# Ordering of constant set-up, value-projection stage and next-tile load in the first mixer tile

A Trainium2 kernel in raw Bass for eight cores, reviewed for correctness before it was run.

## The reference

~~~python
import jax, jax.numpy as jnp
from jax import lax
import numpy as np
D_MODEL = 1024
BATCH = 8
SEQ = 8192
DEPTH = 2
CHUNK = 64
GMLP_BLOCK = 128
A_HEADS = 4
A_HEAD_DIM = 128
D_A = A_HEADS * A_HEAD_DIM
B_GROUPS = 4
D_B = 512
CONV_WIDTH = 3
D_FF = 2816
N_BRANCH = 2
D_IN = 2 * D_A + 3 * D_B + N_BRANCH * D_MODEL
RMS_EPS = 1e-6
LN_EPS = 1e-5
kernel_name = "hybrid_gmlp_shortconv_gated_encoder"
def rms_norm(x, g):
    xf = x.astype(jnp.float32)
    y = xf * lax.rsqrt(jnp.mean(xf * xf, axis=-1, keepdims=True) + RMS_EPS)
    return (y * g.astype(jnp.float32)).astype(x.dtype)
def layer_norm(x, g, b):
    xf = x.astype(jnp.float32)
    mu = jnp.mean(xf, axis=-1, keepdims=True)
    var = jnp.mean(jnp.square(xf - mu), axis=-1, keepdims=True)
    y = (xf - mu) * lax.rsqrt(var + LN_EPS)
    return (y * g.astype(jnp.float32) + b.astype(jnp.float32)).astype(x.dtype)
def causal_dwconv(x, w):
    k, c = w.shape
    return lax.conv_general_dilated(
        x, w[:, None, :].astype(x.dtype), window_strides=(1,), padding=[(k - 1, 0)],
        dimension_numbers=("NWC", "WIO", "NWC"), feature_group_count=c)
def spatial_mask():
    idx = jnp.arange(GMLP_BLOCK) // CHUNK
    return idx[None, :] <= idx[:, None]
def gmlp_branch(u, v, ln_g, ln_b, w_s, b_s, mask):
    bsz, s, _ = u.shape
    u = jax.nn.gelu(u)
    v = layer_norm(jax.nn.gelu(v), ln_g, ln_b)
    vb = v.reshape(bsz, s // GMLP_BLOCK, GMLP_BLOCK, A_HEADS, A_HEAD_DIM)
    w_m = jnp.where(mask[None], w_s, jnp.zeros((), w_s.dtype))
    f = jnp.einsum("hij,bnjhd->bnihd", w_m, vb) + b_s.T[None, None, :, :, None]
    return u * f.reshape(bsz, s, D_A)
def setup_inputs(seed: int = 0) -> dict:
    key = jax.random.key(seed)
    ks = jax.random.split(key, 20)
    n = jax.random.normal
    f32 = jnp.float32
    return {
        "x": n(ks[0], (BATCH, SEQ, D_MODEL), f32),
        "norm1_g": 1.0 + 0.02 * n(ks[1], (DEPTH, D_MODEL), f32),
        "w_in": n(ks[2], (DEPTH, D_MODEL, D_IN), f32) * D_MODEL ** -0.5,
        "b_gate": 0.02 * n(ks[3], (DEPTH, N_BRANCH * D_MODEL), f32),
        "gmlp_ln_g": 1.0 + 0.02 * n(ks[4], (DEPTH, D_A), f32),
        "gmlp_ln_b": 0.02 * n(ks[5], (DEPTH, D_A), f32),
        "w_spatial": n(ks[6], (DEPTH, A_HEADS, GMLP_BLOCK, GMLP_BLOCK), f32) * (0.5 * GMLP_BLOCK ** -0.5),
        "b_spatial": 1.0 + 0.02 * n(ks[7], (DEPTH, A_HEADS, GMLP_BLOCK), f32),
        "w_shortconv": n(ks[8], (DEPTH, CONV_WIDTH, D_B), f32) * CONV_WIDTH ** -0.5,
        "w_branch": n(ks[9], (DEPTH, N_BRANCH, D_A, D_MODEL), f32) * D_A ** -0.5,
        "w_out": n(ks[10], (DEPTH, D_MODEL, D_MODEL), f32) * D_MODEL ** -0.5,
        "norm2_g": 1.0 + 0.02 * n(ks[11], (DEPTH, D_MODEL), f32),
        "w_ffn_up": n(ks[12], (DEPTH, D_MODEL, 2 * D_FF), f32) * D_MODEL ** -0.5,
        "w_ffn_conv": n(ks[13], (DEPTH, CONV_WIDTH, D_FF), f32) * CONV_WIDTH ** -0.5,
        "b_ffn_conv": 0.02 * n(ks[14], (DEPTH, D_FF), f32),
        "w_ffn_down": n(ks[15], (DEPTH, D_FF, D_MODEL), f32) * D_FF ** -0.5,
        "final_g": 1.0 + 0.02 * n(ks[16], (D_MODEL,), f32),
    }
def reference(x, norm1_g, w_in, b_gate, gmlp_ln_g, gmlp_ln_b, w_spatial, b_spatial,
              w_shortconv, w_branch, w_out, norm2_g, w_ffn_up, w_ffn_conv, b_ffn_conv,
              w_ffn_down, final_g):
    mask = spatial_mask()
    cuts = [D_A, 2 * D_A, 2 * D_A + D_B, 2 * D_A + 2 * D_B, 2 * D_A + 3 * D_B,
            2 * D_A + 3 * D_B + D_MODEL]
    for l in range(DEPTH):
        h = rms_norm(x, norm1_g[l])
        z = h @ w_in[l]
        u, v, bg, cg, hb, ga, gb = jnp.split(z, cuts, axis=-1)
        y_a = gmlp_branch(u, v, gmlp_ln_g[l], gmlp_ln_b[l], w_spatial[l], b_spatial[l], mask)
        y_b = bg * causal_dwconv(cg * hb, w_shortconv[l])
        g_a = jax.nn.sigmoid(ga + b_gate[l, :D_MODEL])
        g_b = jax.nn.sigmoid(gb + b_gate[l, D_MODEL:])
        merged = g_a * (y_a @ w_branch[l, 0]) + g_b * (y_b @ w_branch[l, 1])
        x = x + merged @ w_out[l]
        h = rms_norm(x, norm2_g[l])
        up = h @ w_ffn_up[l]
        gate, val = up[..., :D_FF], up[..., D_FF:]
        gate = causal_dwconv(gate, w_ffn_conv[l]) + b_ffn_conv[l]
        x = x + (jax.nn.silu(gate) * val) @ w_ffn_down[l]
    return rms_norm(x, final_g)
~~~

## The kernel before

This version read memory that it had not written, or went out of bounds:

~~~text
RuntimeError: Attempt to read data for sbuf tensor wm_f_72 (id: 36) accessed memory that's potentially conflicting with
  - xs_56 (line 189, 
~~~

~~~python
import contextlib
import numpy as np
import concourse.bass as bass
import concourse.mybir as mybir
from concourse.bass_utils import run_bass_kernel_spmd
F32 = mybir.dt.float32
BF16 = mybir.dt.bfloat16
AF = mybir.ActivationFunctionType
ALU = mybir.AluOpType
D = 1024
DA = 512
DFF = 2816
DIN = 4608
DEPTH = 2
T = 512
NCH = 8
NFF = 22
NSCR = 5
NSQ = 3
NDN = 4
RMS_EPS = 1e-6
LN_EPS = 1e-5
LS = 136
O_N1G, O_BG, O_LNG, O_WSC, O_N2G, O_WFC, O_BFC = 0, 8, 24, 28, 40, 48, 114
O_FG = 2 * LS
NS = O_FG + 8
A_NAMES = ["G0", "G1", "G2", "G3", "G4", "G5", "G7", "PA0", "PB0", "G6", "G8", "PA1", "PB1", "WO0", "WO1"]
A_SIZE = [2048 if n[0] == "P" else 4096 for n in A_NAMES]
A_OFF = [sum(A_SIZE[:i]) for i in range(len(A_NAMES))]
A_TOT = sum(A_SIZE)
NUP = 11
UP_SZ = 4096
U_TOT = NUP * UP_SZ
DN_SZ = NFF * 128
D_TOT = NCH * DN_SZ
class Buf:
    __slots__ = ("name", "w", "rd", "rd_dma", "lo", "hi", "alias")
    def __init__(self, name, lo=0, hi=0):
        self.name = name
        self.w = None
        self.rd = {}
        self.rd_dma = []
        self.lo = lo
        self.hi = hi
        self.alias = None
class Op:
    __slots__ = ("eng", "fn", "deps", "sig", "need", "dma")
class Prog:
    ENGS = ("pe", "act", "dve", "pool", "sp")
    def __init__(self):
        self.q = {e: [] for e in self.ENGS}
        self.dma_cnt = {}
        self.last_dma = {}
        self.final = []
        self.placed = []
    def buf(self, name, lo=0, hi=0):
        b = Buf(name, lo, hi)
        if hi > lo:
            self.placed.append(b)
        return b
    def aliases(self, b):
        if b.alias is None:
            b.alias = [a for a in self.placed if a is not b and a.lo < b.hi and b.lo < a.hi]
        return b.alias
    def add(self, eng, fn, rd=(), wr=(), dma=None):
        op = Op()
        op.eng = eng
        op.fn = fn
        op.need = False
        op.dma = dma
        op.sig = None
        deps = []
        for b in rd:
            if b.w is not None:
                deps.append(b.w)
        for b in wr:
            if b.w is not None:
                deps.append(b.w)
            deps.extend(b.rd.values())
            deps.extend(b.rd_dma)
            for a in self.aliases(b):
                if a.w is not None:
                    deps.append(a.w)
                deps.extend(a.rd.values())
                deps.extend(a.rd_dma)
                a.w = None
                a.rd = {}
                a.rd_dma = []
        if dma is not None and dma in self.last_dma:
            deps.append(self.last_dma[dma])
        seen = set()
        dl = []
        for d in deps:
            if id(d) in seen:
                continue
            seen.add(id(d))
            if eng == "pe" and d.eng == "pe" and d.dma is None:
                continue
            dl.append(d)
            d.need = True
        op.deps = dl
        for b in wr:
            b.w = op
            b.rd = {}
            b.rd_dma = []
        for b in rd:
            if dma is not None:
                b.rd_dma.append(op)
            else:
                b.rd[eng] = op
        if dma is not None:
            self.dma_cnt[dma] = self.dma_cnt.get(dma, 0) + 16
            op.sig = (dma, self.dma_cnt[dma])
            op.need = True
            self.last_dma[dma] = op
        self.q[eng].append(op)
        return op
    def emit(self, block, sems):
        for e in ("pe", "act", "dve", "pool"):
            cnt = 0
            for op in self.q[e]:
                if op.dma is None and op.need:
                    cnt += 1
                    op.sig = (e, cnt)
        def run(e, eng):
            waited = {}
            for op in self.q[e]:
                need = {}
                for d in op.deps:
                    sname, val = d.sig
                    if val > need.get(sname, 0):
                        need[sname] = val
                for sname, val in need.items():
                    if waited.get(sname, 0) >= val:
                        continue
                    eng.wait_ge(sems[sname], val)
                    waited[sname] = val
                ins = op.fn(eng)
                if op.dma is not None:
                    ins.then_inc(sems[op.dma], 16)
                elif op.need:
                    ins.then_inc(sems[e], 1)
            for (fe, sname) in self.final:
                if fe == e:
                    eng.wait_ge(sems[sname], self.dma_cnt[sname])
        @block.tensor
        def _(t):
            run("pe", t)
        @block.scalar
        def _(s):
            run("act", s)
        @block.vector
        def _(v):
            run("dve", v)
        @block.gpsimd
        def _(g):
            run("pool", g)
        @block.sync
        def _(sp):
            run("sp", sp)
class Ring:
    def __init__(self, items):
        self.items = items
        self.i = 0
    def get(self):
        b, ap = self.items[self.i % len(self.items)]
        self.i += 1
        return b, ap
def build(S):
    NT = S // T
    nc = bass.Bass("TRN2", target_bir_lowering=False)
    P = Prog()
    x_d = nc.dram_tensor("x", [NT, 128, NCH * T], F32, kind="ExternalInput")
    o_d = nc.dram_tensor("out", [NT, 128, NCH * T], F32, kind="ExternalOutput")
    wa_d = nc.dram_tensor("w_mix", [DEPTH, 128, A_TOT], F32, kind="ExternalInput")
    wu_d = nc.dram_tensor("w_up", [DEPTH, 128, U_TOT], F32, kind="ExternalInput")
    wd_d = nc.dram_tensor("w_down", [DEPTH, 128, D_TOT], F32, kind="ExternalInput")
    sm_d = nc.dram_tensor("smalls", [128, NS], F32, kind="ExternalInput")
    wmt_d = nc.dram_tensor("wmt", [DEPTH * 4 * 128, 128], F32, kind="ExternalInput")
    lnb_d = nc.dram_tensor("lnb", [1, DEPTH * DA], F32, kind="ExternalInput")
    bsr_d = nc.dram_tensor("bsr", [1, DEPTH * DA], F32, kind="ExternalInput")
    dn_d = nc.dram_tensor("dnscratch", [DEPTH, NCH, 128, DN_SZ], BF16)
    xm_d = [nc.dram_tensor("xmid%d" % i, [NT, 128, NCH * T], F32) for i in range(3)]
    with contextlib.ExitStack() as es:
        arena = es.enter_context(nc.sbuf_tensor("arena", [128, 53140], F32))
        base = nc.sbuf_base - 53140 * 4
        cur = {"o": 0}
        def at(name, shape, dt, off):
            return nc.alloc_sbuf_tensor_at(name, [128] + list(shape), dt, offset=base + off)
        def take(name, shape, dt, nb, n=1):
            off = cur["o"]
            cur["o"] += -(-nb // 32) * 32
            return at(name, shape, dt, off), off
        Z = 106496 + 40992
        wA = at("wA", [A_TOT], BF16, 0)
        wU = at("wU", [U_TOT], BF16, 0)
        wD = at("wD", [NDN, DN_SZ], BF16, U_TOT * 2)
        o = A_TOT * 2
        vns = at("vns", [4, T], BF16, o)
        V_OFF = o
        o += 4096
        yas = at("yas", [4, T], BF16, o)
        YA_OFF = o
        o += 4096
        ybs = at("ybs", [4, T], BF16, o)
        YB_OFF = o
        o += 4096
        gu = at("gu", [4, T], F32, o)
        GU_OFF = o
        o += 8192
        gv = at("gv", [4, T], F32, o)
        mgs = at("mgs", [NCH, T], BF16, o)
        GV_OFF = o
        o += 8192
        hs1 = at("hs1", [NCH, T], BF16, o)
        HS1_OFF = o
        o += 8192
        PB_ST = (T + 2) * 4
        pbs = at("pbs", [2, T + 2], F32, o)
        PB_OFF = o
        o += 2 * PB_ST
        assert o <= Z, (o, Z)
        o = (U_TOT + NDN * DN_SZ) * 2
        acts = at("acts", [NFF, T], BF16, o)
        AC_OFF = o
        o += NFF * T * 2
        gbs = at("gbs", [3, T + 2], F32, o)
        GB_OFF = o
        o += 3 * PB_ST
        assert o <= Z
        cur["o"] = Z
        xs, X_OFF = take("xs", [2, NCH, T], F32, 2 * NCH * T * 4)
        hs0, HS0_OFF = take("hs0", [NCH, T], BF16, NCH * T * 2)
        scr, SC_OFF = take("scr", [NSCR, T], F32, NSCR * T * 4)
        sqs, SQ_OFF = take("sqs", [NSQ, T], BF16, NSQ * T * 2)
        rstd_sb, RS_OFF = take("rstd_sb", [T], F32, T * 4)
        sm, _ = take("sm", [NS], F32, NS * 4)
        wmt_b, _ = take("wmt_b", [DEPTH * 4, 128], BF16, DEPTH * 4 * 256)
        cst, _ = take("cst", [DEPTH * 4, 128], F32, DEPTH * 4 * 512)
        ones_b, _ = take("ones_b", [128], BF16, 256)
        halo_b, _ = take("halo_b", [4, 2], F32, 32)
        halo_g, _ = take("halo_g", [NFF, 2], F32, NFF * 8)
        stats, _ = take("stats", [4, 6], F32, 96)
        mv, _ = take("mv", [4, 2], F32, 32)
        sd4, _ = take("sd4", [4], F32, 16)
        rs4, _ = take("rs4", [4], F32, 16)
        nm4, _ = take("nm4", [4], F32, 16)
        assert cur["o"] <= 53140 * 4, cur["o"]
        wm_f = at("wm_f", [DEPTH * 4, 128], F32, X_OFF + 16384)
        lnb_bc = at("lnb_bc", [DEPTH * DA], F32, X_OFF + 16384 + 4096)
        bsr = at("bsr", [DEPTH * DA], F32, X_OFF + 16384 + 8192)
        ones_f = at("ones_f", [128], F32, X_OFF + 16384 + 12288)
        psb = [es.enter_context(nc.psum_tensor("ps%d" % i, [128, T], F32)) for i in range(8)]
        NW = 8
        sem_names = ["pe", "act", "dve", "pool"] + ["d_m%d" % i for i in range(4)] + \
                    ["d_w%d" % i for i in range(NW)] + ["d_n%d" % i for i in range(NDN)] + \
                    ["d_x%d%d" % (b, h) for b in range(2) for h in range(NCH)] + \
                    ["d_s%d%d" % (b, q) for b in range(2) for q in range(4)]
        sems = {n: es.enter_context(nc.semaphore(n)) for n in sem_names}
        block = es.enter_context(nc.Block())
        cnt = {"w": 0}
        B_const = P.buf("const")
        B_cst = P.buf("cst")
        B_x = [[P.buf("x%d_%d" % (b, c), X_OFF + b * 16384 + c * 2048, X_OFF + b * 16384 + (c + 1) * 2048)
                for c in range(NCH)] for b in range(2)]
        B_stg = P.buf("stg", X_OFF + 16384, X_OFF + 16384 + 12800)
        B_hs = [[P.buf("h%d_%d" % (j, c), off + c * 1024, off + (c + 1) * 1024) for c in range(NCH)]
                for j, off in ((0, HS0_OFF), (1, HS1_OFF))]
        hs = [hs0, hs1]
        B_gu = [P.buf("gu%d" % c, GU_OFF + c * 2048, GU_OFF + (c + 1) * 2048) for c in range(4)]
        B_gv = [P.buf("gv%d" % c, GV_OFF + c * 2048, GV_OFF + (c + 1) * 2048) for c in range(4)]
        B_mg = [P.buf("mg%d" % c, GV_OFF + c * 1024, GV_OFF + (c + 1) * 1024) for c in range(NCH)]
        B_vn = [P.buf("vn%d" % c, V_OFF + c * 1024, V_OFF + (c + 1) * 1024) for c in range(4)]
        B_ya = [P.buf("ya%d" % c, YA_OFF + c * 1024, YA_OFF + (c + 1) * 1024) for c in range(4)]
        B_yb = [P.buf("yb%d" % c, YB_OFF + c * 1024, YB_OFF + (c + 1) * 1024) for c in range(4)]
        B_act = [P.buf("ac%d" % c, AC_OFF + c * 1024, AC_OFF + (c + 1) * 1024) for c in range(NFF)]
        B_wa = [P.buf("wa%d" % i, 2 * A_OFF[i], 2 * (A_OFF[i] + A_SIZE[i])) for i in range(len(A_NAMES))]
        B_wu = [P.buf("wu%d" % i, 2 * i * UP_SZ, 2 * (i + 1) * UP_SZ) for i in range(NUP)]
        B_wd = [P.buf("wd%d" % i, 2 * (U_TOT + i * DN_SZ), 2 * (U_TOT + (i + 1) * DN_SZ)) for i in range(NDN)]
        B_dnd = [[P.buf("dnd%d_%d" % (l, c)) for c in range(NCH)] for l in range(DEPTH)]
        B_xm = [[[P.buf("xm%d_%d_%d" % (i, n, q)) for q in range(4)] for n in range(NT)] for i in range(3)]
        B_halo_b = [P.buf("hb%d" % i) for i in range(4)]
        B_halo_g = [P.buf("hg%d" % i) for i in range(NFF)]
        B_st = P.buf("stats")
        B_rstd = P.buf("rstd")
        R_ps = Ring([(P.buf("ps%d" % i), psb[i]) for i in range(7)])
        B_ss = P.buf("ss")
        ps_ss = psb[7]
        R_scr = Ring([(P.buf("scr%d" % i), scr[:, i, :]) for i in range(NSCR)])
        R_sq = Ring([(P.buf("sq%d" % i), sqs[:, i, :]) for i in range(NSQ)])
        def two(nm, t, off, n):
            return Ring([((P.buf("%s%d" % (nm, i), off + i * PB_ST + 8, off + (i + 1) * PB_ST),
                           P.buf("%sh%d" % (nm, i), off + i * PB_ST, off + i * PB_ST + 8)), t[:, i, :])
                         for i in range(n)])
        R_pb = two("pb", pbs, PB_OFF, 2)
        R_gb = two("gb", gbs, GB_OFF, 3)
        def smc(col):
            return sm[:, col:col + 1]
        def mm(out_ap, lhsT, rhs, start, stop, rd, wr):
            P.add("pe", lambda e: e.matmul(out_ap, lhsT=lhsT, rhs=rhs, start=start, stop=stop), rd=rd, wr=wr)
        def act_fn(out_ap, in_ap, func, rd, wr, scale=None, bias=None):
            kw = {}
            if scale is not None:
                kw["scale"] = scale
            if bias is not None:
                kw["bias"] = bias
            P.add("act", lambda e: e.activation(out=out_ap, in_=in_ap, func=func, **kw), rd=rd, wr=wr)
        def stt(out_ap, in0, scalar, in1, op0, op1, rd, wr):
            P.add("dve", lambda e: e.scalar_tensor_tensor(out=out_ap, in0=in0, scalar=scalar, in1=in1,
                                                          op0=op0, op1=op1), rd=rd, wr=wr)
        def tt(out_ap, in0, in1, op, rd, wr, eng="dve"):
            P.add(eng, lambda e: e.tensor_tensor(out=out_ap, in0=in0, in1=in1, op=op), rd=rd, wr=wr)
        def cp(out_ap, in_ap, rd, wr):
            P.add("dve", lambda e: e.tensor_copy(out=out_ap, in_=in_ap), rd=rd, wr=wr)
        def dma(eng, out_ap, in_ap, sem, rd, wr):
            P.add(eng, lambda e: e.dma_start(out=out_ap, in_=in_ap), rd=rd, wr=wr, dma=sem)
        PH = [("A", 0), ("F", 0), ("A", 1), ("F", 1)]
        NG = 4 * NT
        def wdma(out_ap, in_ap, wr):
            dma("pool", out_ap, in_ap, "d_w%d" % (cnt["w"] % NW), (), wr)
            cnt["w"] += 1
        def load_wA(l, i):
            wdma(wA[:, A_OFF[i]:A_OFF[i] + A_SIZE[i]], wa_d.ap()[l, :, A_OFF[i]:A_OFF[i] + A_SIZE[i]], [B_wa[i]])
        def load_wU(l, i):
            wdma(wU[:, i * UP_SZ:(i + 1) * UP_SZ], wu_d.ap()[l, :, i * UP_SZ:(i + 1) * UP_SZ], [B_wu[i]])
        def cast_wD(l, c):
            wdma(dn_d.ap()[l, c, :, :], wd_d.ap()[l, :, c * DN_SZ:(c + 1) * DN_SZ], [B_dnd[l][c]])
        def src_tile(ph, n):
            if ph == 0:
                return x_d, None
            return xm_d[ph - 1], B_xm[ph - 1][n]
        def load_x(g, parts=2):
            ph, n = g // NT, g % NT
            b = g % 2
            d, bufs = src_tile(ph, n)
            w = NCH // parts
            for h in range(parts):
                c0 = h * w
                rd = [] if bufs is None else bufs[c0 // 2:(c0 + w + 1) // 2]
                dma("sp", xs[:, b, c0:c0 + w, :].rearrange("p c t -> p (c t)"),
                    d.ap()[n, :, c0 * T:(c0 + w) * T], "d_x%d%d" % (b, h), rd, B_x[b][c0:c0 + w])
        def store_x(g, q):
            ph, n = g // NT, g % NT
            b = g % 2
            if ph == 3:
                d, wr = o_d, []
            else:
                d, wr = xm_d[ph], [B_xm[ph][n][q]]
            dma("sp", d.ap()[n, :, 2 * q * T:2 * (q + 1) * T],
                xs[:, b, 2 * q:2 * q + 2, :].rearrange("p c t -> p (c t)"), "d_s%d%d" % (b, q),
                B_x[b][2 * q:2 * q + 2], wr)
        nst = {"n": 0, "pend": []}
        def norm_sq(g, c):
            b = g % 2
            qb, qap = R_sq.get()
            act_fn(qap, xs[:, b, c, :], AF.Square, rd=[B_x[b][c]], wr=[qb])
            nst["pend"].append((qb, qap))
        def norm_sum(k=1):
            for _ in range(k):
                qb, qap = nst["pend"].pop(0)
                i = nst["n"]
                mm(ps_ss[:], ones_b[:], qap, i == 0, i == NCH - 1, rd=[qb, B_const], wr=[B_ss])
                nst["n"] = (i + 1) % NCH
        def norm_rstd():
            assert nst["n"] == 0 and not nst["pend"]
            act_fn(rstd_sb[:], ps_ss[:], AF.Sqrt, rd=[B_ss], wr=[B_rstd], scale=1.0 / D, bias=RMS_EPS)
            P.add("dve", lambda e: e.reciprocal(out=rstd_sb[:], in_=rstd_sb[:]), rd=[B_rstd], wr=[B_rstd])
        def gcol(g):
            k, l = PH[g // NT]
            return l * LS + (O_N1G if k == "A" else O_N2G)
        def hsel(g):
            return (g % 2) if PH[g // NT][0] == "A" else 0
        def norm_apply(g, c):
            b, j = g % 2, hsel(g)
            stt(hs[j][:, c, :], xs[:, b, c, :], smc(gcol(g) + c), rstd_sb[:], ALU.mult, ALU.mult,
                rd=[B_x[b][c], B_rstd, B_const], wr=[B_hs[j][c]])
        def residual(g, c, pb_, pap):
            b = g % 2
            tt(xs[:, b, c, :], xs[:, b, c, :], pap[:], ALU.add, rd=[B_x[b][c], pb_], wr=[B_x[b][c]])
        def aw(name):
            i = A_NAMES.index(name)
            return B_wa[i], A_OFF[i]
        def stage_U(g):
            j = hsel(g)
            wb, wo = aw("G0")
            for c in range(4):
                pb_, pap = R_ps.get()
                for k in range(NCH):
                    mm(pap[:], wA[:, wo + k * 512 + c * 128: wo + k * 512 + (c + 1) * 128], hs[j][:, k, :],
                       k == 0, k == NCH - 1, rd=[wb, B_hs[j][k]], wr=[pb_])
                act_fn(gu[:, c, :], pap[:], AF.Gelu_apprx_tanh, rd=[pb_], wr=[B_gu[c]])
        def stage_OUT(g):
            wbs = [aw("WO0"), aw("WO1")]
            for c in range(NCH):
                wb, wo = wbs[c // 4]
                cc = c % 4
                pb_, pap = R_ps.get()
                for k in range(NCH):
                    mm(pap[:], wA[:, wo + k * 512 + cc * 128: wo + k * 512 + (cc + 1) * 128], mgs[:, k, :],
                       k == 0, k == NCH - 1, rd=[wb, B_mg[k]], wr=[pb_])
                residual(g, c, pb_, pap)
                if c % 2 == 1:
                    store_x(g, c // 2)
        def stage_V(g):
            j = hsel(g)
            wb, wo = aw("G1")
            for b in range(4):
                pb_, pap = R_ps.get()
                for k in range(NCH):
                    mm(pap[:], hs[j][:, k, b * 128:(b + 1) * 128], wA[:, wo + k * 512: wo + (k + 1) * 512],
                       k == 0, k == NCH - 1, rd=[wb, B_hs[j][k]], wr=[pb_])
                act_fn(gv[:, b, :], pap[:], AF.Gelu_apprx_tanh, rd=[pb_], wr=[B_gv[b]])
                P.add("dve", lambda e, b=b: e.bn_stats(out=stats[:, b, :], in_=gv[:, b, :]),
                      rd=[B_gv[b]], wr=[B_st])
                P.add("dve", lambda e, b=b: e.bn_aggr(out=mv[:, b, :], in_=stats[:, b, :]),
                      rd=[B_st], wr=[B_st])
        def ln_finalize():
            act_fn(sd4[:], mv[:, :, 1], AF.Sqrt, rd=[B_st], wr=[B_st], bias=LN_EPS)
            P.add("dve", lambda e: e.reciprocal(out=rs4[:], in_=sd4[:]), rd=[B_st], wr=[B_st])
            stt(nm4[:], mv[:, :, 0], -1.0, rs4[:], ALU.mult, ALU.mult, rd=[B_st], wr=[B_st])
            for b in range(4):
                act_fn(vns[:, b, :], gv[:, b, :], AF.Identity, rd=[B_gv[b], B_st], wr=[B_vn[b]],
                       scale=rs4[:, b:b + 1], bias=nm4[:, b:b + 1])
        def spatial(l):
            so = l * LS
            for hd in range(4):
                pb_, pap = R_ps.get()
                for b in range(4):
                    mm(pap[:, b * 128:(b + 1) * 128], vns[:, b, hd * 128:(hd + 1) * 128],
                       wmt_b[:, l * 4 + hd, :], True, True, rd=[B_vn[b], B_cst], wr=[pb_])
                p3 = pap[:].rearrange("p (b i) -> p b i", b=4)
                cb = cst[:, l * 4 + hd, :].unsqueeze(1).broadcast_to([128, 4, 128])
                stt(p3, p3, smc(so + O_LNG + hd), cb, ALU.mult, ALU.add, rd=[pb_, B_const, B_cst], wr=[pb_])
                tt(yas[:, hd, :], pap[:], gu[:, hd, :], ALU.mult, rd=[pb_, B_gu[hd]], wr=[B_ya[hd]])
        def conv_chunk(g, l, c, after):
            so = l * LS
            j = hsel(g)
            pbB, papB = R_ps.get()
            pbC, papC = R_ps.get()
            pbH, papH = R_ps.get()
            for gi, (nm, pb_, pap_) in enumerate((("G3", pbC, papC), ("G4", pbH, papH), ("G2", pbB, papB))):
                wb_, wo_ = aw(nm)
                for k in range(NCH):
                    mm(pap_[:], wA[:, wo_ + k * 512 + c * 128: wo_ + k * 512 + (c + 1) * 128], hs[j][:, k, :],
                       k == 0, k == NCH - 1, rd=[wb_, B_hs[j][k]], wr=[pb_])
                after(c * 3 + gi)
            csb, csap = R_scr.get()
            act_fn(csap, papC[:], AF.Copy, rd=[pbC], wr=[csb])
            (qb, qh), qap = R_pb.get()
            hb = B_halo_b[c]
            cp(qap[:, 0:2], halo_b[:, c, :], [hb], [qh])
            tt(qap[:, 2:T + 2], csap, papH[:], ALU.mult, rd=[csb, pbH], wr=[qb])
            act_fn(halo_b[:, c, :], qap[:, T:T + 2], AF.Copy, rd=[qb], wr=[hb])
            ab, aap = R_scr.get()
            act_fn(aap, qap[:, 2:T + 2], AF.Copy, rd=[qb, B_const], wr=[ab], scale=smc(so + O_WSC + 8 + c))
            stt(aap, qap[:, 1:T + 1], smc(so + O_WSC + 4 + c), aap, ALU.mult, ALU.add,
                rd=[qb, qh, ab, B_const], wr=[ab])
            stt(aap, qap[:, 0:T], smc(so + O_WSC + c), aap, ALU.mult, ALU.add,
                rd=[qb, qh, ab, B_const], wr=[ab])
            tt(ybs[:, c, :], aap, papB[:], ALU.mult, rd=[ab, pbB], wr=[B_yb[c]])
        def gates_mm(g, l, c):
            so = l * LS
            j = hsel(g)
            grp, cc = c // 4, c % 4
            wga, oga = aw("G%d" % (5 + grp))
            wgb, ogb = aw("G%d" % (7 + grp))
            res = []
            for (w_, o_, bc) in ((wga, oga, 0), (wgb, ogb, 8)):
                pb_, pap = R_ps.get()
                for k in range(NCH):
                    mm(pap[:], wA[:, o_ + k * 512 + cc * 128: o_ + k * 512 + (cc + 1) * 128], hs[j][:, k, :],
                       k == 0, k == NCH - 1, rd=[w_, B_hs[j][k]], wr=[pb_])
                sb_, sap = R_scr.get()
                act_fn(sap, pap[:], AF.Sigmoid, rd=[pb_, B_const], wr=[sb_], bias=smc(so + O_BG + bc + c))
                res.append((sb_, sap))
            return res
        def branch_mm(c, sg):
            grp, cc = c // 4, c % 4
            ps = []
            for (nm, ys, By) in (("PA%d" % grp, yas, B_ya), ("PB%d" % grp, ybs, B_yb)):
                w_, o_ = aw(nm)
                pb_, pap = R_ps.get()
                for k in range(4):
                    mm(pap[:], wA[:, o_ + k * 512 + cc * 128: o_ + k * 512 + (cc + 1) * 128], ys[:, k, :],
                       k == 0, k == 3, rd=[w_, By[k]], wr=[pb_])
                ps.append((pb_, pap))
            for (sb_, sap), (pb_, pap) in zip(sg, ps):
                tt(sap, sap, pap[:], ALU.mult, rd=[sb_, pb_], wr=[sb_])
            tt(mgs[:, c, :], sg[0][1], sg[1][1], ALU.add, rd=[sg[0][0], sg[1][0]], wr=[B_mg[c]])
        def tile_A(g):
            k, l = PH[g // NT]
            n = g % NT
            nxt = g + 1
            stage_U(g)
            if n > 0:
                stage_OUT(g - 1)
            load_x(nxt)
            stage_V(g)
            if g == 0:
                init_consts()
            def after(gi):
                if 2 <= gi <= 9:
                    norm_sum()
                if gi <= 7:
                    norm_sq(nxt, gi)
            for c in range(4):
                conv_chunk(g, l, c, after)
                if c == 2:
                    ln_finalize()
            norm_rstd()
            spatial(l)
            sg = gates_mm(g, l, 0)
            for c in range(NCH):
                nsg = gates_mm(g, l, c + 1) if c + 1 < NCH else None
                branch_mm(c, sg)
                norm_apply(nxt, c)
                sg = nsg
            if n == NT - 1:
                stage_OUT(g)
        def tile_F(g):
            k, l = PH[g // NT]
            so = l * LS
            n = g % NT
            nxt = g + 1 if g + 1 < NG else None
            last = g // NT == 3
            j = hsel(g)
            st8 = {}
            def s1(c):
                i, jj = c // 2, c % 2
                wb_, wo_ = B_wu[i], i * UP_SZ
                pg, apg = R_ps.get()
                pv, apv = R_ps.get()
                for (pb_, ap_, off) in ((pg, apg, 0), (pv, apv, 256)):
                    for kk in range(NCH):
                        mm(ap_[:], wU[:, wo_ + kk * 512 + off + jj * 128: wo_ + kk * 512 + off + (jj + 1) * 128],
                           hs[j][:, kk, :], kk == 0, kk == NCH - 1, rd=[wb_, B_hs[j][kk]], wr=[pb_])
                (gb_, gh_), gap = R_gb.get()
                hg = B_halo_g[c]
                cp(gap[:, 0:2], halo_g[:, c, :], [hg], [gh_])
                act_fn(gap[:, 2:T + 2], apg[:], AF.Copy, rd=[pg], wr=[gb_])
                act_fn(halo_g[:, c, :], apg[:, T - 2:T], AF.Copy, rd=[pg, gh_], wr=[hg])
                ab, aap = R_scr.get()
                act_fn(aap, apg[:], AF.Identity, rd=[pg, B_const], wr=[ab],
                       scale=smc(so + O_WFC + 2 * NFF + c), bias=smc(so + O_BFC + c))
                st8[c] = (gb_, gh_, gap, ab, aap, pv, apv)
            def s2(c):
                gb_, gh_, gap, ab, aap, pv, apv = st8[c]
                stt(aap, gap[:, 1:T + 1], smc(so + O_WFC + NFF + c), aap, ALU.mult, ALU.add,
                    rd=[gb_, gh_, ab, B_const], wr=[ab])
                stt(aap, gap[:, 0:T], smc(so + O_WFC + c), aap, ALU.mult, ALU.add,
                    rd=[gb_, gh_, ab, B_const], wr=[ab])
                act_fn(aap, aap, AF.Silu, rd=[ab], wr=[ab])
            def s3(c):
                gb_, gh_, gap, ab, aap, pv, apv = st8[c]
                tt(acts[:, c, :], aap, apv[:], ALU.mult, rd=[ab, pv], wr=[B_act[c]])
                del st8[c]
            for it in range(NFF + 2):
                if it < NFF:
                    s1(it)
                    if nxt is not None:
                        if it == 8:
                            load_x(nxt)
                        if 12 <= it <= 19:
                            norm_sq(nxt, it - 12)
                        if 14 <= it <= 21:
                            norm_sum()
                    if last and n > 0:
                        if it == 0:
                            norm_sum(2)
                        if it == 1:
                            norm_rstd()
                        if 2 <= it <= 5:
                            final_apply(g - 1, 2 * (it - 2))
                            final_apply(g - 1, 2 * (it - 2) + 1)
                            store_x(g - 1, it - 2)
                if 0 <= it - 1 < NFF:
                    s2(it - 1)
                if 0 <= it - 2 < NFF:
                    s3(it - 2)
            if nxt is not None:
                norm_rstd()
            HEAD = 3
            KS = 17
            pend = []
            def dn_group(c, k0, k1, pb_, pap, slot):
                for kk in range(k0, k1):
                    mm(pap[:], wD[:, slot, kk * 128:(kk + 1) * 128], acts[:, kk, :],
                       kk == 0, kk == NFF - 1, rd=[B_wd[slot], B_act[kk]], wr=[pb_])
            def dn_end(c, pb_, pap, slot):
                residual(g, c, pb_, pap)
                load_dn()
                if last:
                    norm_sq(g, c)
                    if c >= 2:
                        norm_sum()
                elif c % 2 == 1:
                    store_x(g, c // 2)
                if nxt is not None:
                    norm_apply(nxt, c)
            slots = [dn["acq"] + c for c in range(NCH)]
            dn["acq"] += NCH
            for c in range(HEAD):
                pb_, pap = R_ps.get()
                pend.append((c, pb_, pap, slots[c] % NDN))
                dn_group(c, 0, KS, pb_, pap, slots[c] % NDN)
            for (c, pb_, pap, s_) in pend:
                dn_group(c, KS, NFF, pb_, pap, s_)
                dn_end(c, pb_, pap, s_)
            for c in range(HEAD, NCH):
                pb_, pap = R_ps.get()
                dn_group(c, 0, NFF, pb_, pap, slots[c] % NDN)
                dn_end(c, pb_, pap, slots[c] % NDN)
            if last and nxt is None:
                norm_sum(2)
                norm_rstd()
                for q in range(4):
                    final_apply(g, 2 * q)
                    final_apply(g, 2 * q + 1)
                    store_x(g, q)
        def final_apply(g, c):
            b = g % 2
            stt(xs[:, b, c, :], xs[:, b, c, :], smc(O_FG + c), rstd_sb[:], ALU.mult, ALU.mult,
                rd=[B_x[b][c], B_rstd, B_const], wr=[B_x[b][c]])
        dn = {"acq": 0, "ld": 0}
        NDQ = DEPTH * NT * NCH
        def load_dn():
            q = dn["ld"]
            if q >= NDQ:
                return
            dn["ld"] += 1
            l, c, s_ = q // (NT * NCH), q % NCH, q % NDN
            if q % (NT * NCH) < NDN and q > 0 and not dn.get("ok"):
                dn["ld"] -= 1
                return
            dma("sp", wD[:, s_, :], dn_d.ap()[l, c, :, :], "d_n%d" % s_, [B_dnd[l][c]], [B_wd[s_]])
        def first_dn(l):
            dn["ok"] = True
            assert dn["ld"] == l * NT * NCH
            for _ in range(NDN):
                load_dn()
            dn["ok"] = False
        def init_consts():
            P.add("dve", lambda e: e.memset(wm_f[64:128, :, 0:64], 0.0), rd=[B_stg], wr=[B_stg])
            P.add("dve", lambda e: e.tensor_copy(out=wmt_b[:], in_=wm_f[:]), rd=[B_stg], wr=[B_cst])
            for l in range(DEPTH):
                pb_, pap = R_ps.get()
                for hd in range(4):
                    a = l * 4 + hd
                    mm(pap[:, hd * 128:(hd + 1) * 128],
                       lnb_bc[:, l * DA + hd * 128: l * DA + (hd + 1) * 128], wm_f[:, a, :], True, False,
                       rd=[B_stg], wr=[pb_])
                    mm(pap[:, hd * 128:(hd + 1) * 128], ones_f[0:1, :],
                       bsr[0:1, l * DA + hd * 128: l * DA + (hd + 1) * 128], False, True,
                       rd=[B_stg], wr=[pb_])
                P.add("act", lambda e, l=l, pap=pap: e.activation(
                    out=cst[:, l * 4:(l + 1) * 4, :],
                    in_=pap[:].rearrange("p (a i) -> p a i", a=4), func=AF.Copy), rd=[pb_], wr=[B_cst])
        dma("sp", sm[:], sm_d.ap()[:, :], "d_m0", (), [B_const])
        load_x(0, parts=8)
        for i in range(len(A_NAMES)):
            load_wA(0, i)
        P.add("dve", lambda e: e.memset(ones_b[:], 1.0), wr=[B_const])
        P.add("dve", lambda e: e.memset(ones_f[:], 1.0), wr=[B_stg])
        P.add("dve", lambda e: e.memset(halo_b[:], 0.0), wr=B_halo_b)
        P.add("dve", lambda e: e.memset(halo_g[:], 0.0), wr=B_halo_g)
        dma("sp", wm_f[:], wmt_d.ap().rearrange("(a j) i -> j a i", j=128), "d_m1", (), [B_stg])
        dma("sp", lnb_bc[:], lnb_d.ap()[0:1, :].broadcast_to([128, DEPTH * DA]), "d_m2", (), [B_stg])
        dma("sp", bsr[0:1, :], bsr_d.ap()[:, :], "d_m3", (), [B_stg])
        for c in range(NCH):
            norm_sq(0, c)
            norm_sum()
        norm_rstd()
        for c in range(NCH):
            norm_apply(0, c)
        for g in range(NG):
            ph, n = g // NT, g % NT
            kind, l = PH[ph]
            if n == 0 and ph >= 2:
                if kind == "A":
                    P.add("dve", lambda e: e.memset(halo_b[:], 0.0), wr=B_halo_b)
                else:
                    P.add("dve", lambda e: e.memset(halo_g[:], 0.0), wr=B_halo_g)
            if kind == "A":
                tile_A(g)
            else:
                tile_F(g)
            if n == 0 and ph == 0:
                for ll in range(DEPTH):
                    for c in range(NCH):
                        cast_wD(ll, c)
            if n == NT - 1 and ph < 3:
                if kind == "A":
                    for i in range(NUP):
                        load_wU(l, i)
                    first_dn(l)
                else:
                    for i in range(len(A_NAMES)):
                        load_wA(l + 1, i)
        for b in range(2):
            for q in range(4):
                P.final.append(("sp", "d_s%d%d" % (b, q)))
        P.emit(block, sems)
    return nc
def _cols(v):
    return np.ascontiguousarray(v.reshape(-1, 128).T)
def _taps(w):
    k, m = w.shape
    n = m // 128
    return np.ascontiguousarray(w.reshape(k, n, 128).transpose(2, 0, 1).reshape(128, k * n))
def _smalls(inp):
    parts = []
    for l in range(DEPTH):
        parts += [_cols(inp["norm1_g"][l]), _cols(inp["b_gate"][l]), _cols(inp["gmlp_ln_g"][l]),
                  _taps(inp["w_shortconv"][l]), _cols(inp["norm2_g"][l]), _taps(inp["w_ffn_conv"][l]),
                  _cols(inp["b_ffn_conv"][l])]
    parts.append(_cols(inp["final_g"]))
    sm = np.ascontiguousarray(np.concatenate(parts, axis=1).astype(np.float32))
    assert sm.shape == (128, NS), sm.shape
    return sm
def _rows(w):
    k, m = w.shape
    return w.reshape(k // 128, 128, m).transpose(1, 0, 2).reshape(128, -1)
def _mix(inp, l):
    win, wbr, wo = inp["w_in"][l], inp["w_branch"][l], inp["w_out"][l]
    parts = []
    for n in A_NAMES:
        if n[0] == "G":
            i = int(n[1:])
            parts.append(_rows(win[:, i * 512:(i + 1) * 512]))
        elif n[0] == "P":
            i = int(n[2:])
            parts.append(_rows(wbr[0 if n[1] == "A" else 1][:, i * 512:(i + 1) * 512]))
        else:
            i = int(n[2:])
            parts.append(_rows(wo[:, i * 512:(i + 1) * 512]))
    return np.concatenate(parts, axis=1)
def _up(w):
    parts = []
    for i in range(NUP):
        piece = np.concatenate([w[:, i * 256:(i + 1) * 256], w[:, DFF + i * 256:DFF + (i + 1) * 256]], axis=1)
        parts.append(_rows(piece))
    return np.concatenate(parts, axis=1)
def _down(w):
    return np.concatenate([_rows(w[:, c * 128:(c + 1) * 128]) for c in range(NCH)], axis=1)
_NC_CACHE = {}
def kernel(**inputs):
    inp = {k: np.asarray(v) for k, v in inputs.items()}
    x = inp["x"]
    Bsz, S, _ = x.shape
    assert Bsz == 8 and S % T == 0
    NT = S // T
    if S not in _NC_CACHE:
        _NC_CACHE[S] = build(S)
    nc = _NC_CACHE[S]
    shared = {
        "w_mix": np.ascontiguousarray(np.stack([_mix(inp, l) for l in range(DEPTH)])),
        "w_up": np.ascontiguousarray(np.stack([_up(inp["w_ffn_up"][l]) for l in range(DEPTH)])),
        "w_down": np.ascontiguousarray(np.stack([_down(inp["w_ffn_down"][l]) for l in range(DEPTH)])),
        "smalls": _smalls(inp),
        "wmt": np.ascontiguousarray(inp["w_spatial"].transpose(0, 1, 3, 2).reshape(DEPTH * 4 * 128, 128)),
        "lnb": np.ascontiguousarray(inp["gmlp_ln_b"].reshape(1, DEPTH * DA)),
        "bsr": np.ascontiguousarray(inp["b_spatial"].reshape(1, DEPTH * DA)),
    }
    in_maps = []
    for b in range(8):
        m = dict(shared)
        m["x"] = np.ascontiguousarray(
            x[b].T.reshape(NCH, 128, NT, T).transpose(2, 1, 0, 3).reshape(NT, 128, NCH * T))
        in_maps.append(m)
    res = run_bass_kernel_spmd(nc, in_maps, core_ids=list(range(8)))
    out = np.stack([
        np.asarray(r["out"]).reshape(NT, 128, NCH, T).transpose(0, 3, 2, 1).reshape(S, D)
        for r in res.results], axis=0)
    return out.astype(np.float32, copy=False)
~~~

## The change

The spatial-weight constants are staged in the bytes of the second x buffer and folded into `wmt_b` and `cst` by `init_consts`. In the first tile, `tile_A` now runs `stage_V`, then `init_consts`, and only then loads the next x tile into that buffer. Every other tile keeps the earlier order. The staging area thus costs no SBUF of its own.

~~~diff
--- before.py
+++ after.py
@@ -493,12 +493,15 @@
             nxt = g + 1
             stage_U(g)
             if n > 0:
                 stage_OUT(g - 1)
-            load_x(nxt)
-            stage_V(g)
             if g == 0:
+                stage_V(g)
                 init_consts()
+                load_x(nxt)
+            else:
+                load_x(nxt)
+                stage_V(g)
             def after(gi):
                 if 2 <= gi <= 9:
                     norm_sum()
                 if gi <= 7:
~~~

## The check

The check is the build for the chip, then a run in the instruction-level simulator with its race detector on. The run must end, and the outputs must be finite and agree with the reference within bounds. The ways it can end:

A. it passes
B. a data race: two accesses to the same memory (SBUF, PSUM or DRAM) that nothing orders, a PSUM bank conflict among them
C. a semaphore race: a wait that different increments can meet, or an increment or clear that is not ordered with a wait and can change what the wait sees
D. deadlock or hang: instructions wait on each other for ever, whether the build finds the cycle, the simulator stops, or the run times out
E. NaN or inf turns up in an output or on the way
F. wrong values: finite, but they differ from the reference by more than the check allows
G. a read of memory that was never written or still holds another tile's data, or an access out of bounds
H. the build refuses the kernel: no space, an operand or instruction that the hardware rules do not allow, or a check of the builder such as low-precision accumulation
I. the chip stops the program with an error

## The review, before the run

**Staging area against x buffer 1 (highest risk).** `B_stg` covers 12800 bytes from `X_OFF + 16384`, which is chunks 0 to 6 of `xs[1]`. The old order recorded `load_x(1)` first, so the set-up read x bytes through `wm_f`.

In the new order the chain is as follows.
- The `ones_f` memset comes first, then the DMAs on `d_m1`, `d_m2` and `d_m3`. Each waits for the one before through `B_stg.w`.
- The mask memset waits for `d_m3`. `tensor_copy` and the matmuls wait for the mask memset.
- After `init_consts`, `B_stg.w` is the mask memset, `rd["dve"]` is the `tensor_copy` and `rd["pe"]` is the last K=1 matmul.
- The first half of `load_x(1)` waits for all three.

**Second half of that load (least trusted place).** `add` clears an alias once it has been consumed (`a.w = None`, `a.rd = {}`). The DMA of chunks 4 to 7 therefore has no dependency on `bsr` (chunks 4 and 5) or `ones_f` (chunk 6). Both halves are issued from `sp`, and `run` puts the waits in that same stream ahead of the first half. The second half is therefore issued after those waits too. Nothing reads the staging views later, and `load_x(1)` rewrites all eight chunks.

**The same clearing elsewhere, where the writers differ in engine.**
- `wd0` to `wd3` over WO0, WO1, `vns` and `yas`: all on `sp`, in order.
- `gbh1` (dve) over `h1_2`, which `gb0` (act) has cleared: dve has already done the residuals of `stage_OUT`. Those wait for PE work that follows every `hs1` read.
- `vn0` (act) over `wd2`, cleared by the WO1 load: it still waits for the last PE reader of `wd3`, which comes after the last reader of `wd2`.
- `ya0` and `ya1` (dve) over `wd3`, cleared by `vn0`: dve waits for spatial matmuls that read `vns`, so it is ordered through act and PE.
- `mgs` over `gv`: dve waits for act's last read of `gv`.

**Semaphores.** Each compute semaphore has one incrementing engine. DMAs on one semaphore are chained by `last_dma`, so no two are in flight on it. At sequence 8192 a down-slot semaphore reaches 64 × 16 = 1024. Every dependency points to an operation recorded earlier and the queues keep recorded order, so no cycle can form.

**PSUM.** The skill page "PSUM — Partial Sum Buffer" says a start clears the accumulate bits of the whole bank. In `init_consts` each head's two-matmul group ends before the next head starts, and the norm sum has bank 7 to itself. In the FFN, a `pv` bank is reused eight allocations' worth of index later (2c+1 to 2c+8), after `s3(c)` has been recorded. No bank is read by two engines at once, and no VectorE operation takes two PSUM inputs.

**Rings.** Four gate scratch tiles are live out of five. At most three square tiles are live out of three, and reuse waits for the matmul read.

**x and h buffers.** `load_x(g+1)` follows the stores of g-1 through `rd_dma`. The parity of `hsel` needs an even number of tiles. At 8192 there are 16, so the last mixer tile reads `hs1` while the FFN input goes to `hs0`.

**Uninitialised reads.** Both halos are zeroed at the start and again for layer 1. `bsr` and `ones_f` are read only on partition 0, which is written. The two pad columns of the convolution buffers are written from the halos.

**Layouts and numerics.** The mask zeroes j ≥ 64, i < 64 of the transposed weight, which matches the reference. `cst` is `ln_b[d]` times the row sum of the masked weight plus `b_s[i]`. Tap columns, gate bias columns and up/down packing agree with `_smalls`, `_mix`, `_up` and `_down`. The tanh GELU matches JAX's default. Operands are bf16 with fp32 accumulation and an fp32 residual.

**Build rules.** Casting loads are issued from GpSimd, as the skill page "DMA: Bandwidth & Descriptors" requires. The diff adds no new instruction form. What remains open is code after the set-up, which the failed run may not have reached.

Chances: A 82%, B 5%, C 1%, D 2%, E 1%, F 4%, G 3%, H 1%, I 1%.

Forecast: A

## The result

The version passed the check. It also gave the right result on a Trainium2 chip.

## Why

**Staging bytes and x buffer 1.** The views `wm_f`, `lnb_bc`, `bsr` and `ones_f` lie at `X_OFF + 16384` and fill 4096 × 3 + 512 = 12800 bytes. Those bytes are chunks 0 to 6 of `xs[:, 1]`, into which `load_x(1)` writes.

`add` works in recorded order. A write takes the last writer and readers of every alias, then clears them (`a.w = None`, `a.rd = {}`). A read looks only at its own `b.w` and never at aliases.

**The earlier version decides this point.** It recorded `load_x(nxt)` before `init_consts()`. The load took over the staged bytes and emptied `B_stg`. The set-up was recorded next and touched `wm_f` after x data had been sent there. The simulator's message, as far as it is printed, names that pair: a read of `wm_f_72` potentially conflicting with `xs_56`. In that order the mask memset `wm_f[64:128, :, 0:64]` would also have overwritten part of x tile 1; that consequence is read from the code.

**In the new order** `init_consts()` comes first for `g == 0`. The mask memset is then `B_stg.w`, the `tensor_copy` into `wmt_b` is `rd["dve"]`, and the last matmul reading `bsr` is `rd["pe"]`. The first half of `load_x(1)` waits for all three. One PE reader is enough because matmuls complete in order.

**The second half of the load.** Chunks 4 to 7 find `B_stg` already cleared and have no dependency of their own on the staging readers. They are safe because both halves are issued from `sp`, and `run` places the first half's `wait_ge` calls ahead of both `dma_start` calls. Issuing the second half from GpSimd, whose stream holds no wait on the staging readers, would have removed that order (not run).

**The window for the load.** `load_x(nxt)` must come after `init_consts()` and before the first `conv_chunk`. Inside that call `after` records `norm_sq(nxt, gi)`, which reads `xs[:, 1]`. A load recorded later would leave `B_x[1][c].w` empty, and the square would read whatever the buffer then holds, with no wait for the load (not run).

**Place of `stage_V`.** It reads `hs[j]` and `wA` and writes `gv`, `stats` and `mv`. None of these share bytes with the staging area or x buffer 1, so its place relative to the load should not matter.

**Readers of the constants.** `wmt_b` is written on dve and `cst` on act, both under `B_cst`. The act write waits for the dve write, and the second act write waits for the first. `spatial` takes the last of these as its dependency, which covers both tensors.

**Later tiles.** Later mixer tiles keep `load_x(nxt)` ahead of `stage_V`, and nothing uses the staging views after tile 0. Their x loads wait for earlier users of the buffer through `B_x`, including the store's entry in `rd_dma`.

**What is not settled.** The passing run, with the race detector on, covers the sequence length that was used, and that length is not shown. No run isolates the cleared-alias pattern in the `wD`, `vns`, `yas` and `gbs` overlaps; their safety rests on the code and on the pass as a whole. The cost of holding back the first x load was not measured.

## On a chip

The skill page "DMA: Bandwidth & Descriptors" says that two DMAs on one queue are not ordered in completion, so a simulator pass does not by itself show that no overlap depends on queue order. In the changed code both halves of `load_x(1)` are issued after the waits on the staging readers, so their own order does not matter; this rests on the code. The chip run gave the right result, but a single right result does not exclude every rare interleaving; nothing shown measures that.

## The review in hindsight

The forecast was right. The deciding step was following `B_stg` through `init_consts` and stating what the load then waits for: "The first half of `load_x(1)` waits for all three." The second was seeing that the other half has no dependency of its own and closing that by the stream: "The second half is therefore issued after those waits too."

There are two small flaws. The review says a `pv` bank returns "eight allocations' worth of index later (2c+1 to 2c+8)"; `R_ps` has seven banks, and the indices quoted are seven apart. The conclusion stands, because `s3(c)` is recorded before `s1(c+4)`. It also says "Operands are bf16", but the matmuls in `init_consts` take the fp32 views `lnb_bc`, `wm_f`, `ones_f` and `bsr`.

The review did not spell out the other edge of the window: the load must also precede the first `norm_sq(nxt, gi)`, because a read depends only on a write recorded before it.

## What to carry to other kernels

When set-up data borrows the bytes of a working buffer, find the first recorded write to that buffer and check that every reader of the borrowed view is recorded before it. Then check that the write is recorded before the first reader of the new contents. Where a tracker clears an alias once it has been consumed, look at each later write to the same range and name what still orders it: a wait earlier in the same issuing stream, or a chain of waits through another engine. Issue order alone does not order the writes of two DMAs.
